# A change to a kernel

A Trainium2 kernel in raw Bass. Each change is traced through the code before it is run; then its result is given, and at the end why.

## The inputs

From the reference program:

~~~python
D_MODEL = 1024
BATCH = 1
SEQ = 256
DEPTH = 2
BLOCK = 128
EPS = 1e-6
ROPE_BASE = 10000.0
MLA_HEADS = 8
MLA_NOPE = 64
MLA_ROPE = 32
MLA_V = 64
MLA_Q_RANK = 384
MLA_KV_RANK = 256
RET_HEADS = 8
RET_DK = 64
RET_DV = 128
SWA_HEADS = 16
SWA_KV_HEADS = 2
SWA_DIM = 64
WINDOW = 128
SB_HEADS = 8
SB_DIM = 64
D_FF = 3584
N_EXPERTS = 8
TOP_K = 2
MOE_BLOCK = 256
AB_SPLITS = (MLA_Q_RANK, MLA_KV_RANK, MLA_ROPE, RET_HEADS * RET_DK, RET_HEADS * RET_DK, RET_HEADS * RET_DV, RET_HEADS * RET_DV)
AB_IN = sum(AB_SPLITS)
AB_MIX = MLA_HEADS * MLA_V + RET_HEADS * RET_DV
CD_SPLITS = (SWA_HEADS * SWA_DIM, SWA_KV_HEADS * SWA_DIM, SWA_KV_HEADS * SWA_DIM, SB_HEADS * SB_DIM, SB_HEADS * SB_DIM, SB_HEADS * SB_DIM)
CD_IN = sum(CD_SPLITS)
CD_MIX = SWA_HEADS * SWA_DIM + SB_HEADS * SB_DIM
kernel_name = "hybrid_mla_retention_swa_stickbreak_moe"
_drawn_inputs = setup_inputs
def setup_inputs(seed: int = 0) -> dict:
    key = jax.random.key(seed)
    ks = iter(jax.random.split(key, 32))
    NE = (DEPTH + 1) // 2
    NO = DEPTH // 2
    def w(shape, fan_in):
        return jax.random.normal(next(ks), shape, jnp.float32) * (fan_in ** -0.5)
    def gain(shape):
        return 1.0 + 0.02 * jax.random.normal(next(ks), shape, jnp.float32)
    return {
        'x': jax.random.normal(next(ks), (BATCH, SEQ, D_MODEL), jnp.float32),
        'ab_norm': gain((NE, D_MODEL)),
        'ab_w_in': w((NE, D_MODEL, AB_IN), D_MODEL),
        'mla_q_norm': gain((NE, MLA_Q_RANK)),
        'mla_w_uq': w((NE, MLA_Q_RANK, MLA_HEADS * (MLA_NOPE + MLA_ROPE)), MLA_Q_RANK),
        'mla_kv_norm': gain((NE, MLA_KV_RANK)),
        'mla_w_ukv': w((NE, MLA_KV_RANK, MLA_HEADS * (MLA_NOPE + MLA_V)), MLA_KV_RANK),
        'ret_gn': gain((NE, RET_HEADS * RET_DV)),
        'ab_w_out': w((NE, AB_MIX, D_MODEL), AB_MIX),
        'ffn_norm': gain((NE, D_MODEL)),
        'ffn_w_gate': w((NE, D_MODEL, D_FF), D_MODEL),
        'ffn_w_up': w((NE, D_MODEL, D_FF), D_MODEL),
        'ffn_w_down': w((NE, D_FF, D_MODEL), D_FF),
        'cd_norm': gain((NO, D_MODEL)),
        'cd_w_in': w((NO, D_MODEL, CD_IN), D_MODEL),
        'swa_sinks': 0.5 * jax.random.normal(next(ks), (NO, SWA_HEADS), jnp.float32),
        'cd_w_out': w((NO, CD_MIX, D_MODEL), CD_MIX),
        'moe_norm': gain((NO, D_MODEL)),
        'moe_router': w((NO, D_MODEL, N_EXPERTS), D_MODEL),
        'moe_w_gate': w((NO, N_EXPERTS, D_MODEL, D_FF), D_MODEL),
        'moe_w_up': w((NO, N_EXPERTS, D_MODEL, D_FF), D_MODEL),
        'moe_w_down': w((NO, N_EXPERTS, D_FF, D_MODEL), D_FF),
        'final_norm': gain((D_MODEL,)),
    }
def setup_inputs(seed=0):
    import zlib
    import numpy as np
    out = dict(_drawn_inputs(seed))
    spreads = {}
    factors = {'mla_q_norm': 8.0,
     'mla_kv_norm': 3.275,
     'ret_gn': 3.955,
     'cd_norm': 3.147,
     'swa_sinks': 26.665,
     'final_norm': 7.989,
     'ffn_norm': 3.0,
     'moe_norm': 4.513}
    for name, (base, spread) in spreads.items():
        noise = np.random.default_rng([zlib.crc32(name.encode()), seed]).standard_normal(out[name].shape)
        drawn = base * np.exp(spread * noise) if base else spread * noise
        out[name] = __import__('jax').numpy.asarray(drawn.astype(out[name].dtype))
    for name, factor in factors.items():
        out[name] = (out[name] * factor).astype(out[name].dtype)
    return out
~~~

## The kernel

This version passes the check below. Parts that the changes do not touch are left out, as marked.

~~~python
from contextlib import ExitStack
import concourse.bass as bass
from concourse import mybir
F32 = mybir.dt.float32
F32R = mybir.dt.float32r
I32 = mybir.dt.int32
U32 = mybir.dt.uint32
ALU = mybir.AluOpType
ACT = mybir.ActivationFunctionType
AX = mybir.AxisListType.X
P = 128
TB = 2
D = 1024
# ... lines 14 to 20 left out
MLA_H, MLA_D, NOPE = 8, 96, 64
CD_IN = 2816
SWA_H, SWA_KV, HD = 16, 2, 64
C_SK, C_SV, C_BQ, C_BK, C_BV = 1024, 1152, 1280, 1792, 2304
SB_H = 8
# ... lines 26 to 28 left out
FC = 512
# ... lines 30 to 60 left out
def trunk(nc, x, consts, decay_t, ab_w_in, w_uq, w_ukv, ab_w_out, f_gate, f_up, f_down,
          cd_w_in, cd_w_out, router, m_gate, m_up, m_down, moe_gain, final_gain, out):
    with ExitStack() as ctx:
# ... lines 64 to 70 left out
        ARENA = CONST_OFF + (CONST_BYTES + 63) // 64 * 64 + 1024
# ... lines 72 to 85 left out
        def const(name, a=0, b=None):
            o = CONST_AT[name]
            return cst[:, o + a:o + (CONST_WIDTHS[name] if b is None else b)]
# ... lines 89 to 91 left out
        vh = place("vh", [P, TB, 512], at=ARENA + 24576)
# ... lines 93 to 95 left out
        pT_sb = [place(f"pT_sb{i}", [P, 384], at=ARENA + 38912 + 1536 * i) for i in range(2)]
# ... lines 97 to 119 left out
        cT = place("cT", [P, 18, 256], at=ARENA)
# ... lines 121 to 126 left out
        sv1 = place("sv1", [P, TB, 128], at=L1_AT + 22784)
        pT_sb1 = [place(f"pT_sb1{i}", [P, 384], at=L1_AT + 24576 + 1536 * i) for i in range(2)]
        bv1 = place("bv1", [P, TB, 512], at=L1_AT + 27648)
        sb_sp = [place(f"sb_sp{i}", [P, 384], at=L1_AT + 32768 + 1536 * i) for i in range(3)]
        sb_a = [place(f"sb_a{i}", [P, 384], at=L1_AT + 40960 + 1536 * i) for i in range(3)]
# ... lines 132 to 164 left out
        pb = [ctx.enter_context(nc.psum_tensor(f"bank{i}", [P, 512], F32))[:, :] for i in range(8)]
# ... lines 166 to 186 left out
        s_banked, nm_done, exp_done, pT_banked, pT_done, pv_done = (
            sem(n) for n in ("s_banked", "nm_done", "exp_done", "pT_banked", "pT_done", "pv_done"))
# ... lines 189 to 193 left out
        cd_evac, cT_banked, cT_act, cT_dve, p_done = (
            sem(n) for n in ("cd_evac", "cT_banked", "cT_act", "cT_dve", "p_done"))
        z_banked, ln_done, sp_done, acc_banked, t_done, a_done, sb_pv = (
            sem(n) for n in ("z_banked", "ln_done", "sp_done", "acc_banked", "t_done", "a_done",
# ... lines 198 to 218 left out
        vs, as_ = Steps(dve_step), Steps(act_step)
        def f32(ap):
            return ap.bitcast(F32)
        def bc(ap, n, at=1):
            shape = list(ap.shape)
            shape.insert(at, n)
            return ap.unsqueeze(at).to_broadcast(shape)
# ... lines 226 to 229 left out
        def hi_unit(act, src, buf, width, full, unit):
            act.wait_ge(*full)
            act.wait_ge(unit_used, unit + 1)
            nc.scalar.activation(w_hi[:, buf, 0:width], src, ACT.Copy).then_inc(hi_ready, 1)
        def lo_unit(dve, src, buf, width, unit):
            dve.wait_ge(hi_ready, unit + 1)
            nc.vector.tensor_tensor(w_lo[:, buf, 0:width], src, f32(w_hi[:, buf, 0:width]),
                                    ALU.subtract).then_inc(split_ready, 1)
        def sums_of_squares(act, use, by_block):
# ... lines 239 to 244 left out
            nc.scalar.activation(rms, ss, ACT.Sqrt, bias=const("eps", 0, 1), scale=1.0 / D).then_inc(rms_done, 1)
# ... lines 246 to 248 left out
        def turned_act(act, use, gain, dst):
            for k in range(KD):
                act.wait_ge(xT_banked, 4 * use + k // 2 + 1)
                nc.scalar.activation(dst[:, k, :], norm_bank(use, k), ACT.Copy,
                                     scale=const(gain, k, k + 1)).then_inc(xT_hi_done, 1)
        def turned_dve(dve, use, gain):
            for k in range(KD):
                dve.wait_ge(xT_hi_done, KD * use + (k // 2) * 2 + 2)
                nc.vector.scalar_tensor_tensor(
                    out=xT_lo[:, k, :], in0=norm_bank(use, k), scalar=const(gain, k, k + 1),
                    in1=f32(xT_hi[:, k, :]), op0=ALU.mult, op1=ALU.subtract).then_inc(xT_done, 1)
        def norm_bank(use, k):
            return pb[{2: (2, 3, 4, 6), 3: (6, 7, 2, 3)}.get(use, (4, 5, 6, 7))[k // 2]][:, (k % 2) * 256:(k % 2) * 256 + 256]
        def norm_pe(pe, use):
# ... lines 263 to 265 left out
            for k in range(KD):
# ... lines 267 to 270 left out
                for tb in range(TB):
                    src = xn if use == 1 else h
                    ins = nc.tensor.transpose(norm_bank(use, k)[:, tb * P:tb * P + P],
                                              src[:, tb, k * P:k * P + P], const("ident"))
                if k % 2:
                    ins.then_inc(xT_banked, 1)
        def add_to_h(banks, by_block):
            order = [(tb, n) for tb in range(TB) for n in range(2)]
            for tb, n in order if by_block else sorted(order, key=lambda o: o[1]):
                w = slice(n * 512, n * 512 + 512)
# ... lines 281 to 290 stand in the diff
        OUT_SLOTS, OUT_LOADED = (6, 0, 1, 2, 3, 6), (2, 5, 5, 5, 5, 3)
        MLA_S, MLA_PT, MLA_V, RT_BANK = 4, 5, 6, 7
        R_BANK = (7, 7, 7, 6, 7, 6, 7, 6)
# ... lines 294 to 296 left out
        def ab_load(sp, c, half):
            s = (2 * c + half) % 4
            col, w = AB_CHUNKS[c]
            src = ab_w_in[0].rearrange("(k p) n -> p k n", p=P)[:, 4 * half:4 * half + 4, col:col + w]
            sp.dma_start(ring[s][:, 0:4 * w].rearrange("p (k n) -> p k n", k=4), src).then_inc(slot_full[s], 16)
# ... lines 302 to 315 left out
        def l0_hi(act, d):
            src, full, n = l0_src(d)
            hi_unit(act, src, d % NBUF, l0_width(d), (full, 16 * n), d)
        def l0_lo(dve, d):
            lo_unit(dve, l0_src(d)[0], d % NBUF, l0_width(d), d)
        def mla_at(d, lag):
            i = d - 16 - lag
            return i if 0 <= i < MLA_H else None
# ... lines 324 to 330 left out
        def l0_act(act):
            def evac(c):
                act.wait_ge(unit_used, 4 * c + 4 + NBUF)
                col, w = AB_CHUNKS[c]
                for tb in range(TB):
                    dst = (lat_kv[:, tb, :], lat_q[:, tb, :], rqk_raw[:, tb, 0:512], rqk_raw[:, tb, 512:1024],
                           rv[:, tb, 0:512], rv[:, tb, 512:1024], rg[:, tb, 0:512], rg[:, tb, 512:1024])[c]
                    ins = nc.scalar.activation(dst, pb[2 * (c % 2) + tb][:, 0:w], ACT.Silu if c >= 6 else ACT.Copy,
                                               scale=rstd[:, tb:tb + 1])
                ins.then_inc(ab_evac, 1)
            def latent_rms(src, width, at):
# ... lines 342 to 346 left out
                nc.scalar.activation(rs4[:, at:at + 2], ss4[:, at:at + 2], ACT.Sqrt, bias=const("eps", 0, 1),
                                     scale=1.0 / width).then_inc(lat_rms, 1)
# ... lines 349 to 360 left out
            def queries(tb):
                act.wait_ge(qkv_banked, tb + 3)
                act.wait_ge(lat_inverse, 2)
                for nh in range(2):
                    ins = nc.scalar.activation(qh[:, tb, nh * 384:nh * 384 + 384],
                                               pb[((7, 4), (5, 6))[tb][nh]][:, 0:384], ACT.Copy,
                                               scale=ri4[:, tb:tb + 1])
# ... lines 368 to 375 left out
            def r_turned(r):
                act.wait_ge(r_banked, r + 1)
                nc.scalar.activation(rT[:, 2 * r:2 * r + 2, :].rearrange("p h t -> p (h t)"), pb[RT_BANK],
                                     ACT.Copy).then_inc(rT_done, 1)
            def exponentials(i):
# ... lines 381 to 383 left out
                for t, (a, b) in enumerate(((0, P), (P, 384))):
                    nc.scalar.activation(p_sb[i % 2][:, a:b], s_sb[i % 2][:, a:b], ACT.Exp, scale=-1.0,
                                         bias=nm[:, 2 * i + t:2 * i + t + 1],
                                         accum_out=sm[:, 2 * i + t:2 * i + t + 1]).then_inc(exp_done, 1)
            def turned_copy(i):
                act.wait_ge(pT_banked, i + 1)
                if i >= 2:
                    act.wait_ge(pv_done, i - 1)
                nc.scalar.activation(pT_sb[i % 2], pb[MLA_PT][:, 0:384], ACT.Copy).then_inc(pT_done, 1)
            def mixed_hi(k):
                if k < 4:
                    act.wait_ge(pv_done, 2 * k + 2)
# ... lines 396 to 399 left out
                nc.scalar.activation(mixT_part(k, mla_hi, ret_hi), mixT_bank(k), ACT.Copy,
                                     scale=const("g_mix", k, k + 1)).then_inc(mixT_hi_done, 1)
            def deviations(g):
                act.wait_ge(gn_var, g + 1)
                nc.scalar.activation(gn_t[:, 128 + 8 * g:136 + 8 * g].rearrange("p (t i) -> p t i", t=TB),
                                     gn_all[:, :, 4 * g:4 * g + 4, 1], ACT.Sqrt,
                                     bias=const("eps", 0, 1)).then_inc(gn_sd, 1)
# ... lines 407 to 444 left out
        def l0_dve(dve):
            def latent_turned(b0, n, part):
                dve.wait_ge(lat_banked, part + 1)
                for b in range(n):
                    bank = pb[(4, 5 + b // 2)[part]][:, (b % 2) * 256:(b % 2) * 256 + 256]
# ... lines 450 to 465 left out
            def rope_key(tb):
                dve.wait_ge(ab_evac, 1)
                rope(lat_kv[:, tb, KV_RANK:KV_RANK + ROPE].unsqueeze(1), bc(const("cos_m", 32 * tb, 32 * tb + 32), 1),
                     bc(const("sin_m", 32 * tb, 32 * tb + 32), 1), 16, t3[:, 0:1, :], t3[:, 1:2, :],
                     kcat[:, tb, :].rearrange("p (h d) -> p h d", d=MLA_D)[:, :, NOPE:MLA_D],
                     heads=MLA_H).then_inc(kcat_done, 1)
# ... lines 472 to 486 left out
            def minimum(i):
                s = s_sb[i % 2]
                dve.wait_ge(s_banked, i + 1)
# ... lines 490 to 496 left out
            def normalised(i):
# ... lines 498 to 502 left out
                nc.vector.tensor_scalar(p[:, P:384], p[:, P:384], r[:, 1:2], None, ALU.mult).then_inc(mla_p, 1)
            def mixed_lo(k):
                dve.wait_ge(mixT_hi_done, k + 1 if k < 4 else (k | 1) + 1)
                nc.vector.scalar_tensor_tensor(out=mixT_part(k, mla_lo, ret_lo), in0=mixT_bank(k),
                                               scalar=const("g_mix", k, k + 1), in1=f32(mixT_part(k, mla_hi, ret_hi)),
                                               op0=ALU.mult, op1=ALU.subtract).then_inc(mixT_done, 1)
            def decayed(i):
# ... lines 510 to 515 left out
                nc.vector.tensor_tensor(a[:, 0:256], z[:, 0:256], decay[:, i, :], ALU.mult).then_inc(ret_decayed, 1)
                nc.vector.tensor_tensor(a[:, 256:384], z[:, 256:384], decay[:, i, 0:P],
                                        ALU.mult).then_inc(ret_decayed, 1)
# ... lines 519 to 588 left out
        def l0_pe(pe):
# ... lines 590 to 643 left out
            def turn_heads(src, part, banked):
                for i in range(4 * part, 4 * part + 4):
                    for tb in range(TB):
                        c0 = (i % 2) * 256 + tb * P
                        ins = nc.tensor.transpose(pb[qk_banks(part)[i % 4 // 2]][0:MLA_D, c0:c0 + P],
                                                  src[:, tb, i * MLA_D:i * MLA_D + MLA_D], const("ident"))
# ... lines 650 to 660 left out
            def scores(i):
# ... lines 662 to 665 left out
                nc.tensor.matmul(s[:, P:384], q[:, P:256], k[:, 0:256], start=True, stop=True).then_inc(s_banked, 1)
            def turn(i):
                pe.wait_ge(mla_p, i + 1)
                if i:
                    pe.wait_ge(pT_done, i)
                for b in range(3):
                    ins = nc.tensor.transpose(pb[MLA_PT][:, b * P:b * P + P], p_sb[i % 2][:, b * P:b * P + P],
# ... lines 673 to 683 stand in the diff
                    pe.wait_ge(mixT_done, 4)
                if i:
                    pe.wait_ge(ret_decayed, {1: 2, 2: 4, 3: 2}.get(i, 2 * i - 2))
                r, z = half_rows(i), pb[R_BANK[i]]
# ... lines 688 to 690 left out
            def ret_values(i):
                pe.wait_ge(ret_decayed, 16 if i == 4 else 2 * i + 2)
                pe.wait_ge(ab_evac, 5 + i // 4)
                if i == 0:
                    pe.wait_ge(nm_done, MLA_H)
                    pe.wait_ge(pT_done, MLA_H)
                b, c0, a = 4 + 2 * (i // 4), (i % 4) * P, ret_a[i % 4]
                v0, v1 = (rv[:, tb, i * P:i * P + P] for tb in range(TB))
                nc.tensor.matmul(pb[b][:, c0:c0 + P], a[:, 0:P], v0, start=True, stop=True)
                nc.tensor.matmul(pb[b + 1][:, c0:c0 + P], a[:, P:256], v0, start=True, stop=False)
                nc.tensor.matmul(pb[b + 1][:, c0:c0 + P], a[:, 256:384], v1, start=False,
# ... lines 702 to 710 left out
            for d in range(L0_UNITS):
# ... lines 712 to 732 left out
                if d == 16:
                    pe.wait_ge(qT_done, 1)
                if d in RT_AT:
# ... lines 736 to 743 stand in the diff
                    turn(mla_at(d, 1))
                for i in RET_AT.get(d, ()):
                    ret_scores(i)
                for i in RET_V_AT.get(d, ()):
                    ret_values(i)
                if d in (32, 35):
                    turn_mix((d - 32) // 3)
# ... lines 751 to 757 stand in the diff
        OUT1_BANKS = ((2, 3), (4, 5))
        loaded = dict(zip(range(MOE_SLOTS), [12] * 4 + [8] * 2 + [3] + [0] * 7))
        def count_load(s):
# ... lines 761 to 765 left out
        def cd_load(sp, j):
# ... lines 767 to 769 left out
            ks = slice(0, 8) if c == 0 else slice(4 * ((j - 1) % 2), 4 * ((j - 1) % 2) + 4)
            src = cd_w_in[0].rearrange("(k p) n -> p k n", p=P)[:, ks, col:col + width]
            sp.dma_start(ring[s][:, :].rearrange("p (k n) -> p k n", n=width), src).then_inc(slot_full[s], 16)
        def out1_load(sp, i):
            s = OUT1_SLOTS[i][0]
            n, h = OUT1_LOADS[i]
            src = cd_w_out[0, 512 * h:512 * h + 512, 512 * n:512 * n + 512].rearrange("(k p) n -> p k n", p=P)
            sp.dma_start(ring[s].rearrange("p (k n) -> p k n", k=4), src).then_inc(slot_full[s], 16)
# ... lines 778 to 789 left out
            hi_unit(act, d_src(d), (U_CD_IN + d) % NBUF, UNIT, (slot_full[s], 16 * n), U_CD_IN + d)
        def d_lo(dve, d):
            lo_unit(dve, d_src(d), (U_CD_IN + d) % NBUF, UNIT, U_CD_IN + d)
# ... lines 793 to 798 stand in the diff
            return pb[SWA_BANK if k < 8 else SB_BANK][:, 0:256]
        def l1_act(act):
            def evac(c):
                act.wait_ge(unit_used, U_CD_IN + CHUNK_END[c] + NBUF)
                for tb in range(TB):
                    bank, scale = pb[2 * (c % 2) + tb], rstd[:, tb:tb + 1]
                    if c == 0:
                        nc.scalar.activation(kdup[:, tb, :].rearrange("p (g r d) -> p g r d", g=2, r=2),
                                             bc(bank[:, 0:P].rearrange("p (g d) -> p g d", d=HD), 2, 2),
                                             ACT.Copy, scale=scale)
                        ins = nc.scalar.activation(sv1[:, tb, :], bank[:, P:256], ACT.Copy, scale=scale)
                    else:
                        dst = (None, sq1[:, tb, 0:512], sq1[:, tb, 512:1024], bqk1[:, tb, 0:512],
                               bqk1[:, tb, 512:1024], bv1[:, tb, :])[c]
                        ins = nc.scalar.activation(dst, bank, ACT.Copy, scale=scale)
                ins.then_inc(cd_evac, 1)
            def cT_out(r, scale):
                act.wait_ge(cT_banked, r + 1)
                b = T_BLOCKS[r]
                nc.scalar.activation(cT[:, b:b + 2, :].rearrange("p b t -> p (b t)"), pb[T_BANKS[r]], ACT.Copy,
                                     scale=scale).then_inc(cT_act, 1)
            def exponentials(i):
                n = MLA_H + i
                act.wait_ge(nm_done, n + 1)
                act.wait_ge(pT_banked, n - 1)
                for t, (a, b) in enumerate(((0, 129), (129, 386))):
                    nc.scalar.activation(p_sb1[i % 2][:, a:b], s_sb1[i % 2][:, a:b], ACT.Exp, scale=-1.0,
                                         bias=nm[:, 2 * i + t:2 * i + t + 1],
                                         accum_out=sm[:, 2 * i + t:2 * i + t + 1]).then_inc(exp_done, 1)
            def turned_copy(i):
# ... lines 829 to 835 stand in the diff
                else:
# ... lines 837 to 856 stand in the diff
                if d % 2 and 25 <= d <= 31:
                    mixed_hi(8 + (d - 25) // 2)
                if swa_at(d, 2) is not None:
                    turned_copy(swa_at(d, 2))
# ... lines 861 to 866 left out
                if d == 0:
                    sums_of_squares(act, 2, False)
                    nc.scalar.preload_act_table_set("natural_log_exp_and_others")
# ... lines 870 to 877 stand in the diff
                    cT_out(4, 0.125)
                if d == 17:
                    cT_out(6, 0.125)
                if d == 20:
                    cT_out(8, 1.0)
        def l1_dve(dve):
            def cT_out(r):
                dve.wait_ge(cT_banked, r + 1)
                b = T_BLOCKS[r]
                o = cT[:, b:b + 2, :].rearrange("p b t -> p (b t)")
                if r in (0, 7):
                    ins = nc.vector.tensor_copy(o, pb[T_BANKS[r]])
                else:
                    ins = nc.vector.tensor_scalar(o, pb[T_BANKS[r]], 0.125, None, ALU.mult)
                ins.then_inc(cT_dve, 1)
            def minimum(i):
                n = MLA_H + i
                s = s_sb1[i % 2]
                dve.wait_ge(exp_done, 2 * n - 2)
                vs(nc.vector.tensor_scalar(s[:, 0:386:385], const("sinks", i, i + 1).to_broadcast([P, 2]), -1.0, None,
                                           ALU.mult))
# ... lines 899 to 905 stand in the diff
            def normalised(i):
                p, r = p_sb1[i % 2], rsm[:, 2 * i:2 * i + 2]
                dve.wait_ge(exp_done, 2 * (MLA_H + i) + 2)
                vs(nc.vector.reciprocal(r, sm[:, 2 * i:2 * i + 2]))
                vs.settle()
                vs(nc.vector.tensor_scalar(p[:, 1:129], p[:, 1:129], r[:, 0:1], None, ALU.mult))
                nc.vector.tensor_scalar(p[:, 129:385], p[:, 129:385], r[:, 1:2], None, ALU.mult).then_inc(p_done, 1)
            def mixed_lo(k):
                dve.wait_ge(mixT_hi_done, KM + k + 1)
# ... lines 915 to 926 stand in the diff
                    dve.wait_ge(sb_pv, j - 2)
# ... lines 928 to 935 stand in the diff
                    mixed_lo((d - 11) // 2)
                if d % 2 and 25 <= d <= 31:
                    mixed_lo(8 + (d - 25) // 2)
                if d == 4:
# ... lines 940 to 946 stand in the diff
                if d == 0:
                    inverse_rms(dve, 2)
                if swa_at(d, 1) is not None:
                    normalised(swa_at(d, 1))
# ... lines 951 to 956 left out
            for n in range(2):
                dve.wait_ge(unit_used, U_CD_OUT + KM - 1 + n + NBUF)
                for tb in range(TB):
                    w = slice(n * 512, n * 512 + 512)
                    nc.vector.tensor_tensor(h[:, tb, w], h[:, tb, w], pb[OUT1_BANKS[n][tb]], ALU.add).then_inc(h_done, 1)
        def l1_pe(pe):
            def project(d):
# ... lines 964 to 972 left out
                if d == CHUNK_END[3]:
                    pe.wait_ge(cT_dve, 3)
                    pe.wait_ge(cT_act, 2)
                if d == CHUNK_END[4]:
                    pe.wait_ge(cT_dve, 4)
                    pe.wait_ge(cT_act, 3)
                for kk, k in enumerate(ks):
                    for tb in range(TB):
                        t, wk = slice(tb * P, tb * P + P), slice(kk * w, kk * w + w)
# ... lines 982 to 984 left out
            def output(d):
# ... lines 986 to 991 left out
                if (n, kp) == (1, 0):
                    pe.wait_ge(nm_done, MLA_H + SWA_H)
                    pe.wait_ge(pT_done, MLA_H + SWA_H)
                for kk in range(2):
                    k, wk = 2 * kp + kk, slice(kk * 512, kk * 512 + 512)
                    for tb in range(TB):
                        t = slice(tb * P, tb * P + P)
# ... lines 999 to 1001 left out
            def turn_in(r):
                for kk in range(2):
                    b = T_BLOCKS[r] + kk
                    for tb in range(TB):
                        if b < 8:
                            src = sq1[:, tb, b * P:b * P + P]
                        elif b < 10:
                            src = kdup[:, tb, (b - 8) * P:(b - 8) * P + P]
                        else:
                            src = bqk1[:, tb, (b - 10) * P:(b - 10) * P + P]
                        ins = nc.tensor.transpose(pb[T_BANKS[r]][:, kk * 256 + tb * P:kk * 256 + tb * P + P], src,
                                                  const("ident"))
                ins.then_inc(cT_banked, 1)
# ... lines 1015 to 1047 stand in the diff
                nc.tensor.matmul(z[:, 0:256], const("incl"), sp_[:, 0:256], start=False, stop=False,
                                 skip_group_check=True)
                nc.tensor.matmul(z[:, P:256], const("negones"), sp_[:, 256:384], start=False, stop=False,
                                 skip_group_check=True)
# ... lines 1052 to 1062 stand in the diff
                else:
                    output(d)
                if d == 3:
                    pe.wait_ge(cd_evac, 1)
# ... lines 1067 to 1073 left out
                if d == 11:
                    pe.wait_ge(cd_evac, 3)
                    pe.wait_ge(cT_act, 1)
# ... lines 1077 to 1083 left out
                if d == 16:
                    turn_in(6)
                if d == 19:
                    pe.wait_ge(cT_act, 2)
# ... lines 1088 to 1106 stand in the diff
                    if d == 21:
                        pe.wait_ge(cT_act, 4)
                    z_scores(d - 20)
        def f_unit(kind, c):
            if kind == "d":
                return U_FFN + 8 + 12 * c + 4
            return U_FFN + 8 + 12 * (c - 1) + (0 if kind == "g" else 8)
        F_SLOT = dict(g=0, u=2, d=4)
# ... lines 1115 to 1117 left out
        def f_load(sp, kind, c, half):
            s = F_SLOT[kind] + half
            if kind == "d":
                dst = ring[s].rearrange("p (k n) -> p k n", k=2)
                src = f_down[0, bass.ds(c * FC + half * 256, 256), :].rearrange("(k p) n -> p k n", p=P)
            else:
                dst = ring[s].rearrange("p (k n) -> p k n", k=4)
                w = f_gate if kind == "g" else f_up
                src = w[0, half * 512:half * 512 + 512, bass.ds(c * FC, FC)].rearrange("(k p) n -> p k n", p=P)
            sp.dma_start(dst, src).then_inc(slot_full[s], 16)
        def f_hi(act, kind, c, first, units=range(4)):
            for u in units:
                s = F_SLOT[kind] + u // 2
                hi_unit(act, f_src(kind, u // 2, u % 2), u, UNIT, (slot_full[s], 16 * (F_BEFORE[kind] + c + 1)),
                        first + u)
        def f_lo(dve, kind, first, units=range(4)):
            for u in units:
                lo_unit(dve, f_src(kind, u // 2, u % 2), u, UNIT, first + u)
        def f_gate_up(pe, kind, c, first):
            b0 = 0 if kind == "g" else 2
            for u in range(4):
                pe.wait_ge(split_ready, first + u + 1)
# ... lines 1140 to 1150 left out
        def f_down_pe(pe, first, start, stop, fT_hi=fT_hi, fT_lo=fT_lo):
            for t in range(4):
                pe.wait_ge(split_ready, first + t + 1)
                for tb in range(TB):
                    for n in range(2):
                        w, tk = slice(n * 512, n * 512 + 512), slice(tb * P, tb * P + P)
# ... lines 1157 to 1165 left out
        def f_round(act, c):
            act.wait_ge(f_prod, 2 * c + 2)
            nc.scalar.activation(fT_last_hi if isinstance(c, int) and c == NFC - 1 else fT_hi, fg, ACT.Copy).then_inc(f_hi_done, 1)
        def f_prod_dve(dve, c, u_end):
            dve.wait_ge(unit_used, u_end + NBUF)
            for b in range(2):
                dve.wait_ge(f_silu, 2 * c + b + 1)
                v = fg[:, 2 * b:2 * b + 2, :].rearrange("p j t -> p (j t)")
                nc.vector.tensor_tensor(v, v, pb[2 + b], ALU.mult).then_inc(f_prod, 1)
        def f_rest(dve, c):
            dve.wait_ge(f_hi_done, c + 1)
            hi_, lo_ = (fT_last_hi, fT_last_lo) if isinstance(c, int) and c == NFC - 1 else (fT_hi, fT_lo)
            nc.vector.tensor_tensor(lo_, fg, f32(hi_), ALU.subtract).then_inc(f_lo_done, 2)
# ... lines 1179 to 1249 left out
        def m_load(sp, m, e):
            kind, c, half = plan[m]
            s = m_slot[m]
            if kind == "d":
                dst = ring[s].rearrange("p (k n) -> p k n", k=2)
                src = m_down[0, bass.ds(e, 1), c * FC + half * 256:c * FC + half * 256 + 256, :].rearrange(
                    "e (k p) n -> p (e k) n", p=P)
            else:
                dst = ring[s].rearrange("p (k n) -> p k n", k=4)
                w = m_gate if kind == "g" else m_up
                src = w[0, bass.ds(e, 1), half * 512:half * 512 + 512, c * FC:c * FC + FC].rearrange(
                    "e (k p) n -> p (e k) n", p=P)
            sp.dma_start(dst, src).then_inc(slot_full[s], 16)
# ... lines 1263 to 1296 left out
        def gather_act(act, r, q):
            act.wait_ge(gather_banked, 2 * q + (r + 1))
            nc.scalar.activation(xe_hi[:, 4 * r:4 * r + 4, :].rearrange("p k t -> p (k t)"), pb[2 + r],
                                 ACT.Copy).then_inc(gather_hi, 1)
        def gather_dve(dve, r, q):
            dve.wait_ge(gather_hi, 2 * q + (r + 1))
            nc.vector.tensor_tensor(xe_lo[:, 4 * r:4 * r + 4, :].rearrange("p k t -> p (k t)"), pb[2 + r],
                                    f32(xe_hi[:, 4 * r:4 * r + 4, :].rearrange("p k t -> p (k t)")),
                                    ALU.subtract).then_inc(gathered, 1)
# ... lines 1306 to 1330 left out
        def rows_dve(dve, e, q, part):
            dve.wait_ge(rows_banked, q + 1)
            found = pb[7][:, 0:1]
            nc.vector.tensor_scalar(spare_row, found, 0.0, const("spare"), ALU.is_equal, ALU.mult).then_inc(spare_done, 1)
# ... lines 1335 to 1337 left out
            nc.vector.scalar_tensor_tensor(out=row_next, in0=found, scalar=-1.0, in1=spare_row, op0=ALU.add,
                                           op1=ALU.add).then_inc(rows_done, 1)
        def moe_gp(gp, part):
# ... lines 1341 to 1349 left out
            for q in range(q0, q0 + NE - 1):
# ... lines 1351 to 1358 left out
                gp.indirect_dma_start(out=h_rows, out_offset=bass.IndirectOffsetOnAxis(ap=row_to, axis=0),
                                      in_=y_rows, in_offset=None, compute_op=ALU.add).then_inc(added, 16)
# ... lines 1361 to 1366 left out
        def moe_act(act, part):
# ... lines 1368 to 1371 left out
            def turned(c, q):
# ... lines 1373 to 1377 left out
                nc.scalar.activation(hT_hi[c % 2].rearrange("p j t -> p (j t)"), pb[6], ACT.Copy).then_inc(hT_done, 1)
            def outputs(q, last):
                act.wait_ge(*m_used("d", LAST, q))
                act.wait_ge(row_ready, q + 1)
                for n in range(2):
                    dst = y_hi if last else y_rows
                    nc.scalar.activation(dst[:, n * 512:n * 512 + 512], pb[4 + n], ACT.Copy,
                                         scale=place_gate).then_inc(y_scaled, 1)
# ... lines 1386 to 1419 left out
        def moe_dve(dve, part):
            def product(c, q):
                dve.wait_ge(*m_used("u", c, q))
                dve.wait_ge(e_silu, 7 * q + (c + 1))
                nc.vector.tensor_tensor(eh[c % 2], eh[c % 2], pb[2 * (c % 2) + 1], ALU.mult).then_inc(e_prod, 1)
            def rest(c, q):
                dve.wait_ge(hT_done, 7 * q + (c + 1))
                nc.vector.tensor_tensor(hT_lo[c % 2].rearrange("p j t -> p (j t)"), pb[6],
                                        f32(hT_hi[c % 2].rearrange("p j t -> p (j t)")),
                                        ALU.subtract).then_inc(hT_lo_done, 1)
# ... lines 1430 to 1436 left out
            def add():
                dve.wait_ge(h_back, 16 * (part + 1))
                for s in range(4):
                    tb, w = s // 2, slice((s % 2) * 512, (s % 2) * 512 + 512)
                    dve.wait_ge(sc_banked, 4 * part + (s + 1))
                    nc.vector.tensor_tensor(h[:, tb, w], h[:, tb, w], pb[SC_BANKS[s]], ALU.add).then_inc(sc_done, 1)
# ... lines 1443 to 1605 left out
        def route_act(act):
# ... lines 1607 to 1609 left out
            nc.scalar.activation(ex, shf, ACT.Exp).then_inc(exp_logits, 1)
        def route_dve(dve):
            for k in range(KD):
                dve.wait_ge(xT_banked, 12 + k // 2 + 1)
                nc.vector.tensor_scalar(xT32[:, k, :], norm_bank(3, k), const("g_moe", k, k + 1), None,
                                        ALU.mult).then_inc(xT_hi_done, 1)
# ... lines 1616 to 1907 left out
~~~

## The check

Each version is built for the chip and then run in the instruction-level simulator with its race detector on. The run must end, and the outputs must be finite and agree with the reference within bounds. A version can fail by a data race, a semaphore race, a deadlock, NaN or inf, wrong values, a read of memory that it has not written, or a refusal by the build. The simulator fills memory that was never written with NaN and refuses most reads of bytes that still belong to an earlier tile.

## Change 1, to the kernel above

~~~diff
--- before.py
+++ after.py
@@ -281,10 +281,13 @@
                 nc.vector.tensor_tensor(h[:, tb, w], h[:, tb, w], pb[banks[2 * tb + n]], ALU.add).then_inc(h_done, 1)
         def half_rows(i):
             return slice((i % 2) * 64, (i % 2) * 64 + 64)
-        def heads_out(bank, i, v0, v1, a):
-            o = pb[bank][half_rows(i), 0:256]
-            nc.tensor.matmul(o, v0, a[:, 0:256], start=True, stop=False, skip_group_check=True)
-            return nc.tensor.matmul(o[:, P:256], v1, a[:, 256:384], start=False, stop=True, skip_group_check=True)
+        def pair_out(bank, v, a):
+            for first in (True, False):
+                cols, src = (slice(0, 256), slice(0, 256)) if first else (slice(P, 256), slice(256, 384))
+                for r in range(2):
+                    ins = nc.tensor.matmul(pb[bank][half_rows(r), cols], v[r][0 if first else 1], a[r][:, src],
+                                           start=first, stop=not first, skip_group_check=True)
+            return ins
         AB_CHUNKS = ((A_KV, 288), (0, 384), (A_RQK, 512), (A_RQK + 512, 512), (A_RV, 512), (A_RV + 512, 512),
                      (A_RG, 512), (A_RG + 512, 512))
         L0_UNITS = AB_UNITS + KM
@@ -673,11 +676,11 @@
                                               const("ident"))
                 ins.then_inc(pT_banked, 1)
             def values(i):
-                pe.wait_ge(pT_done, i + 1)
-                if i % 2 == 0 and i:
+                pe.wait_ge(pT_done, i + 2)
+                if i:
                     pe.wait_ge(mixT_done, i // 2)
-                v0, v1 = (vh[:, tb, i * 64:i * 64 + 64] for tb in range(TB))
-                heads_out(MLA_V, i, v0, v1, pT_sb[i % 2]).then_inc(pv_done, 1)
+                v = [[vh[:, tb, j * 64:j * 64 + 64] for tb in range(TB)] for j in (i, i + 1)]
+                pair_out(MLA_V, v, pT_sb).then_inc(pv_done, 2)
             def ret_scores(i):
                 pe.wait_ge(rT_done, 4)
                 if i == 3:
@@ -736,8 +739,8 @@
                     turn_ret(RT_AT[d])
                 if mla_at(d, 0) is not None:
                     scores(mla_at(d, 0))
-                if mla_at(d, 2) is not None:
-                    values(mla_at(d, 2))
+                if mla_at(d, 3) is not None and mla_at(d, 3) % 2 == 0:
+                    values(mla_at(d, 3))
                 if mla_at(d, 1) is not None:
                     if d == 17:
                         pe.wait_ge(qT_done, 2)
@@ -751,7 +754,7 @@
         CD_CHUNKS = ((C_SK, 256), (0, 512), (512, 512), (C_BQ, 512), (C_BK, 512), (C_BV, 512))
         CHUNK_END = (2, 6, 10, 14, 18, 22)
         L1_UNITS = CD_UNITS + KM
-        S_BANK, PT_BANK, SWA_BANK, SB_BANK, Z_BANKS = 4, 5, 6, 7, (0, 1)
+        S_BANKS, SWA_BANK, SB_BANK, Z_BANKS = (4, 5), 7, 6, (0, 1)
         T_BANKS = (4, 5, 6, 0, 1, 2, 3, 0, 1)
         T_BLOCKS = (8, 0, 2, 4, 6, 10, 12, 14, 16)
         OUT1_ORDER = ((0, 0), (0, 1), (0, 2), (1, 0), (0, 3), (1, 1), (1, 2), (1, 3), (0, 4), (1, 4), (0, 5), (1, 5))
@@ -793,6 +796,8 @@
         def swa_at(d, lag):
             i = d - 7 - lag
             return i if 0 <= i < SWA_H else None
+        def pt_bank(i):
+            return pb[5 if i == SWA_H - 1 else 6][:, 0:384]
         def mixT1_lo(k):
             return mixT1_lo_swa[:, k, :] if k < 8 else mixT1_lo_sb[:, k - 8, :]
         def mixT1_bank(k):
@@ -829,7 +834,7 @@
                 n = MLA_H + i
                 act.wait_ge(pT_banked, n + 1)
                 act.wait_ge(pv_done, n - 1)
-                nc.scalar.activation(pT_sb1[i % 2], pb[PT_BANK][:, 0:384], ACT.Copy).then_inc(pT_done, 1)
+                nc.scalar.activation(pT_sb1[i % 2], pt_bank(i), ACT.Copy).then_inc(pT_done, 1)
             def mixed_hi(k):
                 if k < 8:
                     act.wait_ge(pv_done, MLA_H + 2 * k + 2)
@@ -837,20 +842,22 @@
                     act.wait_ge(sb_pv, 2 * (k - 8) + 2)
                 nc.scalar.activation(mixT1_hi[:, k, :], mixT1_bank(k), ACT.Copy).then_inc(mixT_hi_done, 1)
             def ln_part(j):
-                b = sb_sp[j % 3]
-                act.wait_ge(z_banked, j + 1)
-                if j >= 3:
-                    act.wait_ge(acc_banked, j - 2)
-                as_(nc.scalar.activation(b, pb[Z_BANKS[j % 2]][:, 0:384], ACT.Abs))
+                for i in (j, j + 1):
+                    act.wait_ge(z_banked, j + 2)
+                    if i >= 3:
+                        act.wait_ge(acc_banked, i - 2)
+                    as_(nc.scalar.activation(sb_sp[i % 3], pb[Z_BANKS[i % 2]][:, 0:384], ACT.Abs))
                 as_.settle()
-                as_(nc.scalar.activation(b, b, ACT.Exp, scale=-1.0))
+                for i in (j, j + 1):
+                    as_(nc.scalar.activation(sb_sp[i % 3], sb_sp[i % 3], ACT.Exp, scale=-1.0))
                 as_.settle()
-                nc.scalar.activation(b, b, ACT.Ln, bias=1.0).then_inc(ln_done, 1)
+                for i in (j, j + 1):
+                    nc.scalar.activation(sb_sp[i % 3], sb_sp[i % 3], ACT.Ln, bias=1.0).then_inc(ln_done, 1)
             def weights(j):
                 act.wait_ge(t_done, j + 1)
                 nc.scalar.activation(sb_a[j % 3], sb_a[j % 3], ACT.Exp).then_inc(a_done, 1)
             for d in range(L1_UNITS):
-                if 0 <= d - 21 < SB_H:
+                if 0 <= d - 21 < SB_H and d % 2:
                     ln_part(d - 21)
                 if d % 2 and 11 <= d <= 25:
                     mixed_hi((d - 11) // 2)
@@ -870,8 +877,9 @@
                     act.wait_ge(rstd_done, 3)
                 if swa_at(d, 1) is not None:
                     exponentials(swa_at(d, 1))
-                if 0 <= d - 22 < SB_H:
+                if 0 <= d - 22 < SB_H and d % 2 == 0:
                     weights(d - 22)
+                    weights(d - 21)
                 if d in (10, 14, 18):
                     evac(CHUNK_END.index(d))
                 if d == 13:
@@ -899,7 +907,7 @@
                 dve.wait_ge(s_banked, n + 1)
                 vs(nc.vector.scalar_tensor_tensor(out=s[:, 1:385], in0=const("dist"),
                                                   scalar=2.0 ** (-8.0 * (i + 1) / SWA_H),
-                                                  in1=pb[S_BANK][:, 0:384], op0=ALU.mult, op1=ALU.subtract))
+                                                  in1=pb[S_BANKS[i % 2]][:, 0:384], op0=ALU.mult, op1=ALU.subtract))
                 vs.settle()
                 vs(nc.vector.tensor_reduce(nm[:, 2 * i:2 * i + 1], s[:, 0:129], AX, ALU.min))
                 nc.vector.tensor_reduce(nm[:, 2 * i + 1:2 * i + 2], s[:, 129:386], AX, ALU.min).then_inc(nm_done, 1)
@@ -915,12 +923,14 @@
                 nc.vector.tensor_tensor(mixT1_lo(k), mixT1_bank(k), f32(mixT1_hi[:, k, :]),
                                         ALU.subtract).then_inc(mixT_done, 1)
             def softplus(j):
-                dve.wait_ge(ln_done, j + 1)
-                z, sp_ = pb[Z_BANKS[j % 2]][:, 0:384], sb_sp[j % 3]
-                vs(nc.vector.scalar_tensor_tensor(out=sp_, in0=z, scalar=0.0, in1=sp_, op0=ALU.max, op1=ALU.add))
+                for i in (j, j + 1):
+                    dve.wait_ge(ln_done, j + 2)
+                    z, sp_ = pb[Z_BANKS[i % 2]][:, 0:384], sb_sp[i % 3]
+                    vs(nc.vector.scalar_tensor_tensor(out=sp_, in0=z, scalar=0.0, in1=sp_, op0=ALU.max, op1=ALU.add))
                 vs.settle()
-                v = sp_.rearrange("p (b q) -> p b q", q=P)[:, 0:3:2, :]
-                nc.vector.tensor_tensor(v, v, bc(const("before"), 2), ALU.mult).then_inc(sp_done, 1)
+                for i in (j, j + 1):
+                    v = sb_sp[i % 3].rearrange("p (b q) -> p b q", q=P)[:, 0:3:2, :]
+                    nc.vector.tensor_tensor(v, v, bc(const("before"), 2), ALU.mult).then_inc(sp_done, 1)
             def masked(j):
                 dve.wait_ge(acc_banked, j + 1)
                 if j >= 3:
@@ -928,8 +938,9 @@
                 nc.vector.tensor_tensor(sb_a[j % 3], pb[Z_BANKS[j % 2]][:, 0:384], const("sb_neg"),
                                         ALU.add).then_inc(t_done, 1)
             for d in range(L1_UNITS):
-                if 0 <= d - 22 < SB_H:
+                if 0 <= d - 22 < SB_H and d % 2 == 0:
                     masked(d - 22)
+                    masked(d - 21)
                 if swa_at(d, 1) is not None:
                     minimum(swa_at(d, 1))
                 if d % 2 and 11 <= d <= 25:
@@ -940,7 +951,7 @@
                     cT_out(0)
                 if d == 7:
                     cT_out(1)
-                if 0 <= d - 21 < SB_H:
+                if 0 <= d - 21 < SB_H and d % 2:
                     softplus(d - 21)
                 if d + 3 < L1_UNITS:
                     d_lo(dve, d + 3)
@@ -1015,33 +1026,40 @@
             def scores(i):
                 if i:
                     pe.wait_ge(nm_done, MLA_H + i)
-                q, k = cT[half_rows(i), i // 2, :], cT[half_rows(i), 8 + i // 8, :]
-                s = pb[S_BANK]
-                nc.tensor.matmul(s[:, 0:P], q[:, 0:P], k[:, 0:P], start=True, stop=True)
-                nc.tensor.matmul(s[:, P:384], q[:, P:256], k[:, 0:256], start=True, stop=True).then_inc(s_banked, 1)
+                for out_, tq, tk in ((slice(0, P), slice(0, P), slice(0, P)),
+                                     (slice(P, 384), slice(P, 256), slice(0, 256))):
+                    for j in (i, i + 1):
+                        ins = nc.tensor.matmul(pb[S_BANKS[j % 2]][:, out_], cT[half_rows(j), j // 2, tq],
+                                               cT[half_rows(j), 8 + j // 8, tk], start=True, stop=True)
+                ins.then_inc(s_banked, 2)
             def turn(i):
                 pe.wait_ge(p_done, i + 1)
                 if i:
                     pe.wait_ge(pT_done, MLA_H + i)
                 for b in range(3):
-                    ins = nc.tensor.transpose(pb[PT_BANK][:, b * P:b * P + P],
+                    ins = nc.tensor.transpose(pt_bank(i)[:, b * P:b * P + P],
                                               p_sb1[i % 2][:, 1 + b * P:1 + b * P + P], const("ident"))
                 ins.then_inc(pT_banked, 1)
             def values(i):
-                pe.wait_ge(pT_done, MLA_H + i + 1)
-                if i % 2 == 0 and i:
+                pe.wait_ge(pT_done, MLA_H + i + 2)
+                if i:
                     pe.wait_ge(mixT_done, KM + i // 2)
-                v0, v1 = (sv1[:, tb, (i // 8) * HD:(i // 8) * HD + HD] for tb in range(TB))
-                heads_out(SWA_BANK, i, v0, v1, pT_sb1[i % 2]).then_inc(pv_done, 1)
+                g = slice((i // 8) * HD, (i // 8) * HD + HD)
+                pair_out(SWA_BANK, [[sv1[:, tb, g] for tb in range(TB)]] * 2, pT_sb1).then_inc(pv_done, 2)
             def z_scores(j):
-                if j >= 2:
-                    pe.wait_ge(t_done, j - 1)
-                r, z = half_rows(j), pb[Z_BANKS[j % 2]]
-                q, k = cT[r, 10 + j // 2, :], cT[r, 14 + j // 2, :]
-                nc.tensor.matmul(z[:, 0:256], k[:, 0:P], q[:, 0:256], start=True, stop=False,
-                                 skip_group_check=True)
-                nc.tensor.matmul(z[:, 256:384], k[:, P:256], q[:, P:256], start=False, stop=False,
-                                 skip_group_check=True).then_inc(z_banked, 1)
+                if j:
+                    pe.wait_ge(t_done, j)
+                for part in range(2):
+                    for i in (j, j + 1):
+                        r, z = half_rows(i), pb[Z_BANKS[i % 2]]
+                        q, k = cT[r, 10 + i // 2, :], cT[r, 14 + i // 2, :]
+                        if part == 0:
+                            nc.tensor.matmul(z[:, 0:256], k[:, 0:P], q[:, 0:256], start=True, stop=False,
+                                             skip_group_check=True)
+                        else:
+                            ins = nc.tensor.matmul(z[:, 256:384], k[:, P:256], q[:, P:256], start=False, stop=False,
+                                                   skip_group_check=True)
+                ins.then_inc(z_banked, 2)
             def log_after(j):
                 pe.wait_ge(sp_done, j + 1)
                 z, sp_ = pb[Z_BANKS[j % 2]], sb_sp[j % 3]
@@ -1052,11 +1070,13 @@
                 nc.tensor.matmul(z[:, 256:384], const("incl"), sp_[:, 256:384], start=False, stop=True,
                                  skip_group_check=True).then_inc(acc_banked, 1)
             def weigh(j):
-                pe.wait_ge(a_done, j + 1)
-                if j % 2 == 0 and j:
+                pe.wait_ge(a_done, j + 2)
+                if j:
                     pe.wait_ge(mixT_done, KM + 8 + j // 2)
-                v0, v1 = (bv1[:, tb, j * HD:j * HD + HD] for tb in range(TB))
-                heads_out(SB_BANK, j, v0, v1, sb_a[j % 3]).then_inc(sb_pv, 1)
+                else:
+                    pe.wait_ge(pT_done, MLA_H + SWA_H - 1)
+                v = [[bv1[:, tb, i * HD:i * HD + HD] for tb in range(TB)] for i in (j, j + 1)]
+                pair_out(SB_BANK, v, (sb_a[j % 3], sb_a[(j + 1) % 3])).then_inc(sb_pv, 2)
             for d in range(L1_UNITS):
                 if d < CD_UNITS:
                     project(d)
@@ -1088,19 +1108,20 @@
                     pe.wait_ge(cd_evac, 5)
                     turn_in(7)
                     turn_in(8)
-                if 0 <= d - 23 < SB_H:
+                if 0 <= d - 23 < SB_H and d % 2:
                     weigh(d - 23)
-                if swa_at(d, 0) is not None:
+                if swa_at(d, 0) is not None and d % 2:
                     scores(swa_at(d, 0))
-                if swa_at(d, 2) is not None:
-                    if d == 9:
+                if swa_at(d, 3) is not None and d % 2 == 0:
+                    values(swa_at(d, 3))
+                if swa_at(d, 1) is not None:
+                    if d == 8:
                         pe.wait_ge(cT_act, 1)
-                    values(swa_at(d, 2))
-                if swa_at(d, 1) is not None:
                     turn(swa_at(d, 1))
-                if 0 <= d - 21 < SB_H:
+                if 0 <= d - 21 < SB_H and d % 2:
                     log_after(d - 21)
-                if 0 <= d - 20 < SB_H:
+                    log_after(d - 20)
+                if 0 <= d - 20 < SB_H and d % 2 == 0:
                     if d == 20:
                         pe.wait_ge(cT_dve, 5)
                         pe.wait_ge(cT_act, 3)
~~~

### Trace

1. The hunks, in order.
 - `heads_out` becomes `pair_out(bank, v, a)`: four matmuls into one bank, partitions 0:64 and 64:128.
 - L0 `values` takes a pair, runs at lag 3 on even heads, and increments `pv_done` by 2.
 - L1 banks: scores in 4 and 5, `SWA_BANK` 7, `SB_BANK` 6. `pt_bank(i)` is bank 6, or bank 5 for head 15.
 - ACT: `turned_copy` reads `pt_bank(i)`, `ln_part` takes a pair at odd d, `weights` runs twice at even d.
 - DVE: `minimum` reads `S_BANKS[i % 2]`, `softplus` takes a pair, `masked` runs twice.
 - PE: paired `scores`, `values`, `z_scores`, `weigh`; `log_after` runs twice; the step conditions gain parities.

2. `pair_out`: could one start clear the other head's bits? The outputs are partitions 0:64 and 64:128, which are different quadrants. The Trainium skill (PSUM) states that a first matmul clears the bank only over the quadrants it writes. The two starts come first, then two accumulations into columns 128:256, whose bits are set by then. The operands keep their previous shapes: a 128x64 stationary, 256 or 128 columns. This is sound.

3. L0 `values`: i=0 at d=19, i=2 at 21, i=6 at 25. It waits `pT_done` 2, 4, 8. `turn(1)` is issued at d=18, so copy 1 can be produced before values(0). `turned_copy(2)` waits `pv_done` 1 and gets 2; `turned_copy(3)` waits 2. `turned_copy(4)` waits 3 and is met by 4. Each time the pair that used the buffer is finished. The `mixT_done` wait is i//2 for i=2, 4, 6, covering earlier pairs. `mixed_hi(k)` waits 2k+2, produced at d=2k+19, which is also where the old values(2k+1) produced it. No cycle appears in the printed lines; the ACT placement in L0 is left out.

4. L1 `scores`: i = d-7 at d=7, 9, ..., 21, so i=0, 2, ..., 14. From i=2 on it waits `nm_done` 8+i, meaning both earlier minima have read banks 4 and 5. `s_banked` goes 8 to 10 at i=0; minimum(0) wants 9, minimum(1) wants 10. At i=14 it reaches 24 and minimum(15) wants 24. Even heads use rows 0:64 with bank 4 and odd heads rows 64:128 with bank 5, so the two row tiles never share a bank. On first use, banks 4 and 5 held turn-ins 0 and 1; the wait for `cT_dve` that the query block needs is in left-out lines.

5. L1 `turn` and bank 6: turn(0) at d=8 follows `if d == 8: pe.wait_ge(cT_act, 1)`, so turn-in 2 in bank 6 has been copied out. Later turns wait `pT_done` 8+i. Head 15 at d=23 writes bank 5 after `p_done` 16, which follows its minimum. weigh(0) at d=23 writes bank 6 after `pT_done` 23, meaning copies 0 to 14. That copy 14 sits on ACT at d=23 and needs turn(14) at PE d=22 and `pv_done` 21, given by values(12) at d=22. No cycle.

6. L1 `values`: i=0 at d=10, i=8 at d=18, i=14 at d=24. It waits `pT_done` 8+i+2; turn(i+1) was at d=i+9. `turned_copy(i)` waits `pv_done` 7+i: for i=2 this is 9, met by 10; for i=3 it is 10. `mixed_hi(k)` at d=11+2k waits 10+2k, which values(2k) at d=10+2k gives. This closes.

7. The stick-breaking buffers: `masked` for 4 and 5 at d=26 waits `sb_pv` 2 and 3, and weigh(2) at d=25 gives 4. For 6 and 7 it waits 4 and 5, and weigh(4) at d=27 gives 6. `ln_part(2)` touches `sb_sp[2]` and `sb_sp[0]`; the latter waits `acc_banked` 1, from log_after(0) at d=21. `softplus` waits `ln_done` j+2 before either bank read and settles before `sp_done`, so log_after(0) cannot write bank 0 under a reader. `z_scores(2)` waits `t_done` 2, so both banks have been read by `masked`.

8. First use of the Z banks. The pair now starts at d=20 with i=0 in bank 0 and i=1 in bank 1. What held these? `T_BANKS = (4, 5, 6, 0, 1, 2, 3, 0, 1)` puts turn-in 7 in bank 0 and turn-in 8 in bank 1, both issued by PE just before d=20 after `cd_evac` 5. Their readers are DVE `cT_out(7)` (among `r in (0, 7)`) and ACT `if d == 20: cT_out(8, 1.0)`.

9. Which wait orders ACT's read of bank 1 before the new write? ACT's copies are r=2, 4, 6, 8, so `cT_act` 4 marks copy 8. At d=20 PE waits only `cT_dve` 5 and `cT_act` 3. The wait for 4 stands under `if d == 21:`, inside the block now guarded by `0 <= d - 20 < SB_H and d % 2 == 0`. With d odd that block is never entered, so the wait is never emitted. Before the change, z_scores(1) ran at d=21 behind it.

10. Does another wait supply the order? At d=20, values(10) waits `pT_done` 20, signalled by ACT's `turned_copy(11)`, which precedes copy 8 in ACT's body. turn(12) waits `p_done` 13; that goes back to exponentials(12), again earlier in ACT's d=20 body than `cT_out(8, 1.0)`. project(20) depends on split units ACT issued at earlier steps. `cT_act` 3 is copy 6 at d=17. None of these marks the completion of copy 8.

11. Hence the matmul for i=1, `z[:, 0:256]` in bank 1, and ACT's read of bank 1 in `cT_out(8)` are unordered, on the same bank and quadrants. The Trainium skill (PSUM) says such an overlap of TensorE write and ScalarE read is a collision and that readers get wrong data. In time, ACT may well start copy 8 while DVE normalises head 12, so values might survive; the missing edge remains on every schedule.

12. Tail: output (1, 0) into banks 4 and 5 waits `nm_done` 24 and `pT_done` 24, so head 15's transposes in bank 5 are read first. This closes.

13. Weighing: the waits examined show no deadlock, and `pair_out`'s flags are right. The one fault is the dead `cT_act` 4 wait, certain in the program text. The forecast is a race on PSUM bank 1 at d=20, reported before any value comparison.

Verdict before the run: it fails with a data race (chance of passing: 4 in 100).

### Result

The version failed with a data race.

~~~text
PsumBankConflict: PSUM bank conflict (core 0): PE WRITE(bank1) and the earlier Activation READ(bank1) both use PSUM bank 1, partitions 0-31, and nothing orders them: the earlier instruction is Activation instruction #349 and engine PE is only synchronized with Activation instructions through #348.
Prior Instruction I-1816 : ACT Activation wait:S[cT_banked]>=9 out=[dt.float32@cT_104_set+4096:[[4608, 128], [1, 512]]] in=[dt.float32@bank1_set:[[512, 128], [1, 512]], 0, 1, 0] func=ActivationFunctionType.Copy  update:S[cT_act]++1
Current Instruction I-6457 :  PE Matmult out=[dt.float32@bank1_set:[[512, 128], [1, 256]]] in=[dt.float32@cT_104_set+297472:[[4608, 64], [1, 256]], dt.float32@cT_104_set+298496:[[4608, 64], [1, 128]]] start_tensor_calc=True stop_tensor_calc=False tile_size=(64, 128) tile_position=(64, 0) 
~~~

## Trying a fix

Step 9 found this: Activation #349 (I-1816, waiting `cT_banked` 9) is `cT_out(8)`; I-6457 is head 1's first matmul in bank 1. PE is synchronized only through #348, so `cT_act` 4 must be awaited at d=20, before the paired `z_scores(0)`.

~~~diff
--- before.py
+++ after.py
@@ -1125,6 +1125,4 @@
                     if d == 20:
                         pe.wait_ge(cT_dve, 5)
-                        pe.wait_ge(cT_act, 3)
-                    if d == 21:
                         pe.wait_ge(cT_act, 4)
                     z_scores(d - 20)
~~~

The count 4 includes copy 8, so its read of bank 1 precedes head 1's matmul. The new risk is a cycle. In the printed ACT lines, copy 8 follows `turned_copy(11)` and `exponentials(12)`, which need turns 11 and 10, values(8) and scores(12), all issued before this wait; turn-in 8 is too. The paired buffer counts also close by hand. A second fault resting on left-out lines remains possible. Chance of passing: 87 in 100.

The patched version passed the check.

The pass confirms that the wait for `cT_act` 4 before the first pair supplies the missing order without a deadlock in the simulator; the patched version was not run on a chip. It cures the fault and keeps the pairing. Head 0's matmul, which uses bank 0, now also waits for copy 8, so that possible overlap is given up; the missing order needs the wait only before head 1's first matmul, inside the pair. The printed lines show no other parity-excluded wait.

## Why change 1 failed

The deciding rule is the message's: two engines on the same bank and partitions need an order. Before the change the live `d == 21` wait stood ahead of head 1.

The Trainium skill's page on PSUM says that such an overlap raises `PSUM_COLLISION` and mostly gives the reader wrong data. On a chip the copied values would thus be at risk whenever the two overlap in time, and also if the matmul came first, since the copy would then read head 1's scores; neither case was tried on a chip.

The trace in hindsight. The forecast of a failure was right, and by the true cause. Step 9 decided it, with step 8 naming the holder of bank 1 and step 10 excluding an indirect order.

Two points rest on unprinted lines without saying so: r=2 as the first ACT copy, in steps 5 and 9, and step 10's placing of the split units for `project(20)`. Step 4 leaves the first use of banks 4 and 5 to a left-out wait. Step 11's timing, "values might survive", is a guess and not run.

The patched version differs only in the wait, so its pass leaves the paired matmuls, the bank moves and the deadlock checks of steps 2 to 7 and 12 without an objection in the simulator.

To carry over. When loop work is paired and its guard becomes a parity test, check every `if d == ...` wait nested inside for a step the guard now excludes, and check that the wait for the second item's bank still comes before that item's first write to it.
